# A change to a kernel

A Trainium2 kernel in raw Bass. Each change is traced through the code before it is run; then its result is given, and at the end why.

## The inputs

From the reference program:

~~~python
D_MODEL = 1024
BATCH = 1
SEQ = 512
DEPTH = 1
CHUNK = 64
EPS = 1e-6
NEG_INF = -1e30
CONV_CH = 512
CONV_K = 31
N_Q_HEADS = 8
N_KV_HEADS = 2
HEAD_DIM = 64
Q_GROUP = N_Q_HEADS // N_KV_HEADS
ATTN_WIDTH = N_Q_HEADS * HEAD_DIM
KV_WIDTH = N_KV_HEADS * HEAD_DIM
WINDOW = 128
WINDOW_CHUNKS = WINDOW // CHUNK
BAND = WINDOW_CHUNKS * CHUNK
N_BRANCH = 2
OFF_CONV = 0
OFF_Q = OFF_CONV + 2 * CONV_CH
OFF_K = OFF_Q + ATTN_WIDTH
OFF_V = OFF_K + KV_WIDTH
OFF_GATE = OFF_V + KV_WIDTH
IN_COLS = OFF_GATE + N_BRANCH * D_MODEL
PEER_HEADS = 8
PEER_NKEYS = 128
PEER_N = PEER_NKEYS * PEER_NKEYS
PEER_QDIM = 256
PEER_HALF = PEER_QDIM // 2
PEER_TOPK = 16
PEER_BLOCK = 128
N_MOD = 6
kernel_name = "hybrid_conv_swa_peer_block"
_drawn_inputs = setup_inputs
def setup_inputs(seed: int = 0) -> dict:
    key = jax.random.key(seed)
    ks = jax.random.split(key, 24)
    f32 = jnp.float32
    nrm = lambda k, shape, sc: jax.random.normal(k, shape, f32) * sc
    return {
        "x": nrm(ks[0], (BATCH, SEQ, D_MODEL), 1.0),
        "c": nrm(ks[1], (BATCH, D_MODEL), 1.0),
        "w_ada": nrm(ks[2], (DEPTH, D_MODEL, N_MOD * D_MODEL), D_MODEL ** -0.5),
        "b_ada": nrm(ks[3], (DEPTH, N_MOD * D_MODEL), 0.02),
        "g_norm1": 1.0 + nrm(ks[4], (DEPTH, D_MODEL), 0.02),
        "w_in": nrm(ks[5], (DEPTH, D_MODEL, IN_COLS), D_MODEL ** -0.5),
        "w_dw": nrm(ks[6], (DEPTH, CONV_K, CONV_CH), CONV_K ** -0.5),
        "b_dw": nrm(ks[7], (DEPTH, CONV_CH), 0.02),
        "ln_g": 1.0 + nrm(ks[8], (DEPTH, CONV_CH), 0.02),
        "ln_b": nrm(ks[9], (DEPTH, CONV_CH), 0.02),
        "w_conv_out": nrm(ks[10], (DEPTH, CONV_CH, D_MODEL), CONV_CH ** -0.5),
        "w_attn_out": nrm(ks[11], (DEPTH, ATTN_WIDTH, D_MODEL), ATTN_WIDTH ** -0.5),
        "attn_sinks": nrm(ks[12], (DEPTH, N_Q_HEADS), 0.5),
        "w_out": nrm(ks[13], (DEPTH, D_MODEL, D_MODEL), D_MODEL ** -0.5),
        "g_norm2": 1.0 + nrm(ks[14], (DEPTH, D_MODEL), 0.02),
        "w_pq": nrm(ks[15], (DEPTH, D_MODEL, PEER_HEADS * PEER_QDIM), D_MODEL ** -0.5),
        "sub_keys": nrm(ks[16], (DEPTH, PEER_HEADS, 2, PEER_NKEYS, PEER_HALF), PEER_HALF ** -0.5),
        "peer_u": nrm(ks[17], (DEPTH, PEER_N, D_MODEL), D_MODEL ** -0.5),
        "peer_v": nrm(ks[18], (DEPTH, PEER_N, D_MODEL), PEER_TOPK ** -0.5),
        "g_final": 1.0 + nrm(ks[19], (D_MODEL,), 0.02),
    }
def setup_inputs(seed=0):
    import zlib
    import numpy as np
    out = dict(_drawn_inputs(seed))
    spreads = {}
    factors = {'b_ada': 2.745,
     'g_norm1': 5.462,
     'b_dw': 6.081,
     'ln_g': 27.589,
     'ln_b': 27.118,
     'attn_sinks': 8.0,
     'g_norm2': 16.569,
     'g_final': 7.839}
    for name, (base, spread) in spreads.items():
        noise = np.random.default_rng([zlib.crc32(name.encode()), seed]).standard_normal(out[name].shape)
        drawn = base * np.exp(spread * noise) if base else spread * noise
        out[name] = jnp.asarray(drawn.astype(out[name].dtype))
    for name, factor in factors.items():
        out[name] = (out[name] * factor).astype(out[name].dtype)
    return out
~~~

## The kernel

This version passes the check below. Parts that the changes do not touch are left out, as marked.

~~~python
import math
import numpy as np
import concourse.bass as bass
from concourse import mybir
from contextlib import ExitStack
P = 128
D = 1024
T = 512
KT = D // P
TB = T // P
CT = 4
TAPS = 31
HEADS = 8
HD = 64
PAIRS = HEADS // 2
KEYS = 256
PH = 8
NK = 128
TOPK = 16
SLOTS = PH * TOPK
ROWBUF = 8
EPS = 1e-6
# ... lines 23 to 30 stand in the diff
N_RMS1 = 0
N_CONV = 1
N_QKV = N_CONV + 2 * CT
N_LN = N_QKV + 6
N_PROJ = N_LN + 2
N_WOUT = N_PROJ + 2 * KT
N_RMS2 = N_WOUT + KT
N_PQ = N_RMS2 + 1
N_TOK = N_PQ + 2 * PH
# ... lines 40 to 46 stand in the diff
    with ExitStack() as ctx:
        def sb(name, shape, dt=f32):
            return ctx.enter_context(nc.sbuf_tensor(name, shape, dt))
        def sem(name):
            return ctx.enter_context(nc.semaphore(name))
        big = sb("big", [P, 4 * D * 4])
        wring = big[:, 0:8 * D].rearrange("p (s j k c) -> p s j k c", s=4, j=2, k=KT)
        hT = big[:, 8 * D:12 * D].rearrange("p (k t) -> p k t", k=KT)
        nT = big[:, 12 * D:16 * D].rearrange("p (k t) -> p k t", k=KT)
        mid = sb("mid", [P, 6 * D])
# ... lines 57 to 59 left out
        bias = low[:, 2 * D:4 * D].rearrange("p (h k) -> p h k", k=KEYS)
        aring = low[:, :].rearrange("p (s c) -> p s c", s=4)
        colv = sb("colv", [P, 208])
        rowv = sb("rowv", [P, HEADS + D])
        ident = sb("ident", [P, P])
        ones = sb("ones", [P, P])
        eps = sb("eps", [P, 1])
# ... lines 67 to 79 stand in the diff
        nmx = sb("nmx", [P, 2, 2])
        mx = sb("mx", [P, 2, 2])
        rs = sb("rs", [P, 2, 2])
        es = sb("es", [P, 2, 2])
        den = sb("den", [P, 2, 2])
        rden = sb("rden", [P, 2, 2])
        dot1 = sb("dot1", [P, ROWBUF])
        dots = sb("dots", [P, SLOTS])
        act_w = sb("act_w", [P, SLOTS])
        islot = sb("islot", [P, ROWBUF], i32)
# ... lines 90 to 95 stand in the diff
        front = ExitStack()
        gates = front.enter_context(nc.sbuf_tensor("gates", [P, 2 * KT, T], f32))
        PADT = T + TAPS - 1
        WORK = CT * PADT + CT * T + 2 * T + PAIRS * T + T
        W = front.enter_context(nc.sbuf_tensor("work", [P, WORK], f32))
        u = W[:, 0:CT * PADT].rearrange("p (m t) -> p m t", m=CT)
# ... lines 102 to 112 left out
        As = sb("As", [P, 2, 2, DT], f32r)
        Us = sb("Us", [P, 2, 2, D], f32r)
        Vs = sb("Vs", [P, 2, 2, D], f32r)
# ... lines 116 to 119 left out
        gfin = rowv[:, HEADS:HEADS + D]
# ... lines 121 to 130 left out
        eight = lambda o: att[:, o:o + TB * 2 * TOPK]
        vals, vidx = (eight(o).rearrange("p (b s k) -> p b s k", b=TB, s=2) for o in (0, 128))
        vidf = [eight(o).rearrange("p (b s k) -> p b s k", b=TB, s=2) for o in (256, 384)]
        posa = eight(512).rearrange("p (s b k) -> p s b k", b=TB, s=2).bitcast(u32)
        best, pos, seg, low4, sh, mask, c15 = (
# ... lines 136 to 155 stand in the diff
        small_here = sem("small_here")
        x_here = sem("x_here")
# ... lines 158 to 164 left out
        consts = sem("consts")
        cond_ready = sem("cond_ready")
        tile_done = sem("tile_done")
        bank_free = [sem(f"bank_free{b}") for b in range(BANKS)]
# ... lines 169 to 171 left out
        scaled = sem("scaled")
# ... lines 173 to 180 left out
        dve_turn = sem("dve_turn")
        y_ready, yc_ready, yn_ready, silu_ready = sem("y_ready"), sem("yc_ready"), sem("yn_ready"), sem("silu_ready")
# ... lines 183 to 185 left out
        pool_step = sem("pool_step")
        sm_in, sm_exp = sem("sm_in"), sem("sm_exp")
# ... lines 188 to 194 stand in the diff
        gel_ready, a_ready, ahi_ready, alo_ready = (sem(f"{w}_ready") for w in ("gel", "a", "ahi", "alo"))
        idx_ready = sem("idx_ready")
        slot_copied, pool_turn = sem("slot_copied"), sem("pool_turn")
        row_here = [sem(f"row_here{b}") for b in range(ROWBUF)]
# ... lines 199 to 201 left out
        def freed(eng, n):
            eng.wait_ge(bank_free[n % BANKS], n // BANKS + 1)
        block = ctx.enter_context(nc.Block())
        @block.sync
        def _(sp):
            sp.dma_start(colv[:, :], cols).then_inc(small_here, 16)
            def load_round(r, wait):
                for s in range(4):
                    if wait:
                        sp.wait_ge(pair_begun, r * 4 + s - 2)
# ... lines 212 to 214 left out
            def load_ada(g, wait):
                for e in range(4):
                    if wait:
                        sp.wait_ge(ada_used, g * 4 + e - 3)
# ... lines 219 to 221 left out
            sp.dma_start(hT, xT).then_inc(x_here, 16)
# ... lines 223 to 225 left out
            sp.dma_start(mid[:, :], wqkv).then_inc(qkvw_here, 16)
            with sp.Fori(2 * KT // 4, MODS * KT // 4) as g:
                load_ada(g, True)
            sp.dma_start(ident[:, :], identd).then_inc(late_here, 16)
            sp.dma_start(rowv[:, :], rows).then_inc(late_here, 16)
            sp.wait_ge(ada_used, MODS * KT)
            sp.dma_start(bias, biasd).then_inc(late_here, 16)
# ... lines 233 to 265 stand in the diff
            for e in range(2):
                sp.wait_ge(out_done[e], 16 * TB // 2)
        @block.gpsimd
        def _(pool):
            nc.gpsimd.memset(ones[:, :], 1.0).then_inc(consts, 1)
            nc.gpsimd.memset(eps[:, :], EPS).then_inc(consts, 1)
            nc.gpsimd.memset(u[:, :, 0:TAPS - 1], 0.0).then_inc(consts, 1)
            nc.gpsimd.iota(iotan[:, :], pattern=[[1, NK]], base=0, channel_multiplier=0,
                           allow_small_or_imprecise_dtypes=True).then_inc(consts, 1)
            for k in range(KT):
# ... lines 276 to 281 stand in the diff
                for e in range(2):
                    n = [e * STEPS]
                    h = h2 * 2 + e
                    def pstep(ins):
# ... lines 286 to 288 left out
                        nc.gpsimd.sem_inc(pool_turn, 1)
                    pool.wait_ge(pos_ready, h + 1)
                    for half, dst in enumerate((isel, jsel)):
# ... lines 292 to 297 left out
                        i = nc.gpsimd.tensor_tensor(dst[:, :, bass.ds(h, 1), :].rearrange("p b a k -> p b (a k)"),
                                                    x[:, :, :, 0], x[:, :, :, 1], ALU.add)
                        if half == 0:
# ... lines 301 to 306 stand in the diff
                        pool.wait_ge(row_used, k0 + (r0 - ROWBUF + s + 1))
                    nc.gpsimd.tensor_copy(islot[:, s:s + 1], eidx[:, bass.ds(k0 + s, 1)]).then_inc(slot_copied, 1)
                    pool.wait_ge(slot_copied, k0 + (r0 + s + 1))
                    nc.gpsimd.sem_inc(pool_turn, 1)
                    nc.gpsimd.indirect_dma_start(
# ... lines 312 to 318 stand in the diff
            with pool.Fori(0, SLOTS // ROWBUF) as group:
                fetch(pv, group * ROWBUF, SLOTS, True)
        @block.tensor
        def _(pe):
            def bank(n):
                if n >= BANKS:
                    pe.wait_ge(bank_free[n % BANKS], n // BANKS)
                return ps[:, n % BANKS, :]
            def column_sums(n, sq0, count):
                o = bank(n)
                for k in range(count):
                    pe.wait_ge(sq_ready, sq0 + k + 1)
                    mm = nc.tensor.matmul(o, ones[:, :], sq[:, (sq0 + k) % 2, :], start=(k == 0), stop=(k == count - 1))
                    mm.then_inc(sq_used if k < count - 1 else tile_done, 1)
# ... lines 333 to 344 left out
            pe.wait_ge(consts, 1)
# ... lines 346 to 387 left out
            def att_out(a):
                b, m = divmod(a, PAIRS)
                tiles = (1,) if b == 0 else (0, 1)
# ... lines 391 to 441 left out
            with pe.Fori(0, 2) as r:
                for s in range(4):
# ... lines 444 to 449 left out
                    pe.wait_ge(bank_free[(N_PQ + 2 * s) % BANKS], r * 2 + (N_PQ + 2 * s) // BANKS + 1)
                    pe.wait_ge(bank_free[(N_PQ + 2 * s + 1) % BANKS], r * 2 + (N_PQ + 2 * s + 1) // BANKS + 1)
# ... lines 452 to 476 left out
            for q, src in enumerate((isel, jsel, gw)):
                o = bank(N_LIST + q)
                for b in range(DB):
                    mm = nc.tensor.transpose(o[:, b * P:(b + 1) * P],
                                             src[:, b + 1, :, :].rearrange("p h k -> p (h k)"), ident[:, :])
                mm.then_inc(tile_done, 1)
# ... lines 483 to 527 stand in the diff
            act.wait_ge(small_here, 16)
            f(cond[:, :], ccol, ACT.Silu).then_inc(cond_ready, 1)
            def squares(src, n0, used, count, need):
                for k in range(count):
                    need(k)
                    if k >= 2:
                        act.wait_ge(sq_used, used + k - 1)
# ... lines 535 to 541 stand in the diff
                    act.wait_ge(scaled, stage * KT + k + 1)
                    f(nT[:, k, :], nT[:, k, :], ACT.Identity, scale=coef[:, stage, k:k + 1],
                      bias=mod[:, shift0 + k:shift0 + k + 1]).then_inc(n_ready, 1)
            act.wait_ge(x_here, 16)
            squares(lambda k: hT[:, k, :], 0, 0, KT, lambda k: None)
            act.wait_ge(consts, 3)
# ... lines 548 to 550 left out
            for m in range(CT):
# ... lines 552 to 555 left out
                f(sg[:, m % 2, :], ps[:, n % BANKS, :], ACT.Sigmoid).then_inc(bank_free[n % BANKS], 1)
            for j in range(6):
                n = N_QKV + j
                act.wait_ge(tile_done, n + 1)
                dst = (qT[:, j, :] if j < 4 else kT[:, :] if j == 4 else
                       vtok[:, :, :].rearrange("p b d -> p (b d)"))
                f(dst, ps[:, n % BANKS, :], ACT.Copy, scale=HD ** -0.5 if j < 4 else 1.0
                  ).then_inc(bank_free[n % BANKS], 1)
            def att_evac(a):
# ... lines 565 to 568 left out
                f(view(ptsb[:, a % 2, :, :].rearrange("p c q -> p (c q)")), view(PT_B), ACT.Copy).then_inc(pt_ready, 1)
# ... lines 570 to 590 left out
            squares(lambda k: y[:, k, :], KT, KT - 1, CT, lambda k: act.wait_ge(yc_ready, k + 1))
            root(N_LN + 1, CT * P)
            for m in range(CT):
                act.wait_ge(yn_ready, m + 1)
                f(y[:, m, :], y[:, m, :], ACT.Silu, scale=ln_g[:, m:m + 1], bias=ln_b[:, m:m + 1]).then_inc(silu_ready, 1)
# ... lines 596 to 599 left out
            for k in range(KT):
                act.wait_ge(n_ready, KT + k + 1)
                f(xs[:, 0, k, :], nT[:, k, P:T], ACT.Copy).then_inc(xhi_ready, 1)
            nc.scalar.sem_inc(sc_ready, 1)
            nc.scalar.sem_inc(sc_free, 2)
            with act.Fori(0, PH // 2) as h2:
                h = h2 * 2
                for e in range(2):
                    for half in range(2):
                        n0 = N_PQ + 2 * e + half
                        act.wait_ge(tile_done, h * 2 + n0 + 1)
                        f(qh[:, e, half, :], ps[:, n0 % BANKS, :], ACT.Copy).then_inc(bank_free[n0 % BANKS], 1)
                    act.wait_ge(sc_done, h + e + 1)
                    act.wait_ge(sc_free, h + e + 1)
                    for c in range(2):
                        i = f(sc[:, e, 4 * c:4 * c + 4, :].rearrange("p r n -> p (r n)"), ps[:, 4 + c, :], ACT.Copy)
                    i.then_inc(sc_ready, 1)
            act.wait_ge(sm_in, 1)
            f(gw[:, :, :, :], gw[:, :, :, :], ACT.Exp).then_inc(sm_exp, 1)
# ... lines 619 to 625 stand in the diff
                f(g2row[:, half * T:(half + 1) * T], ps[:, n % BANKS, :], ACT.Copy).then_inc(bank_free[n % BANKS], 1)
            for q in range(3):
# ... lines 628 to 674 stand in the diff
                act.wait_ge(y_sq, b + 1)
                f(sstd[:, b:b + 1], ssum[:, b:b + 1], ACT.Sqrt, bias=eps[:, 0:1], scale=1.0 / D).then_inc(y_std, 1)
        @block.vector
        def _(dve):
            v = nc.vector
            count = [0]
            def step(ins):
                count[0] += 1
                ins.then_inc(dve_step, 1)
            def settled():
                dve.wait_ge(dve_step, count[0])
# ... lines 686 to 697 stand in the diff
            dve.wait_ge(cond_ready, 1)
            def modulation(q):
                for k in range(KT):
# ... lines 701 to 709 left out
                    else:
                        i.then_inc(macc_ready, 1)
                        dve.wait_ge(macc_ready, q + 1)
                        v.sem_inc(ada_used, 1)
# ... lines 714 to 719 left out
            v.scalar_tensor_tensor(coef[:, 0, :], mod[:, KT:2 * KT], 1.0, g1, ALU.add, ALU.mult).then_inc(mod_ready, 1)
            dve.wait_ge(consts, 4)
            for m in range(CT):
# ... lines 723 to 726 left out
                v.tensor_tensor(u[:, m, TAPS - 1:PADT], ps[:, n % BANKS, :], sg[:, m % 2, :], ALU.mult
                                ).then_inc(bank_free[n % BANKS], 1)
# ... lines 729 to 780 left out
                for k in range(2 * a, min(2 * a + 2, TAPS)):
                    conv_tap(k)
# ... lines 783 to 799 stand in the diff
                    dve.wait_ge(gates_ready, 4)
                dve.wait_ge(tile_done, n + 2)
                v.tensor_tensor(gates[:, d, :], ps[:, n % BANKS, :], gates[:, d, :], ALU.mult
                                ).then_inc(bank_free[n % BANKS], 1)
                v.tensor_tensor(gates[:, KT + d, :], ps[:, (n + 1) % BANKS, :], gates[:, KT + d, :], ALU.mult
                                ).then_inc(bank_free[(n + 1) % BANKS], 1)
# ... lines 806 to 809 left out
            for d in range(KT):
                n = N_WOUT + d
                dve.wait_ge(tile_done, n + 1)
                v.scalar_tensor_tensor(hT[:, d, :], ps[:, n % BANKS, :], mod[:, 2 * KT + d:2 * KT + d + 1], hT[:, d, :],
                                       ALU.mult, ALU.add).then_inc(bank_free[n % BANKS], 1)
# ... lines 815 to 823 left out
            def hsettled(h, e, k):
                dve.wait_ge(dve_step, h * k + base + per[0])
                v.sem_inc(dve_turn, 1)
# ... lines 827 to 911 left out
            v.tensor_tensor(gv, gv, gsum[:, :].unsqueeze(2).broadcast_to([P, TB * PH, TOPK]), ALU.mult
                            ).then_inc(list_in, 1)
            v.scalar_tensor_tensor(eidx[:, :], isel[:, 0, :, :].rearrange("p h k -> p (h k)"), float(NK),
                                   jsel[:, 0, :, :].rearrange("p h k -> p (h k)"), ALU.mult, ALU.add
# ... lines 916 to 922 stand in the diff
                                    lists[:, 1, bass.ds(it * 16 + 4 * c, 4)].unsqueeze(2).broadcast_to([P, 4, NK]),
                                    ALU.is_equal)
                    for t in range(4):
                        tok = it * 16 + 4 * c + t
# ... lines 927 to 950 stand in the diff
                v.tensor_tensor_reduce(out=row[:, s, :], in0=row[:, s, :], in1=n_tok, scale=1.0, scalar=0.0,
                                       op0=ALU.mult, op1=ALU.add, accum_out=dot1[:, s:s + 1]).then_inc(row_used, 1)
            def dots_out(g):
                dve.wait_ge(row_used, g * ROWBUF + ROWBUF)
                v.tensor_copy(dots[:, bass.ds(g * ROWBUF, ROWBUF)], dot1[:, :]).then_inc(dots_ready, 1)
                dve.wait_ge(dots_ready, g + 1)
            def add_row(g, s):
                dve.wait_ge(row_here[s], (g + 1) * 16)
                dve.wait_ge(row_used, g * ROWBUF + (s - 1))
# ... lines 960 to 999 stand in the diff
                step(v.tensor_tensor(yout[:, b % 2, :], src, g2row, ALU.mult))
                settled()
                v.tensor_tensor(yout[:, b % 2, :], yout[:, b % 2, :], h_tok[:, b, :], ALU.add).then_inc(y_sum, 1)
                dve.wait_ge(y_std, b + 1)
                step(v.reciprocal(srstd[:, b:b + 1], sstd[:, b:b + 1]))
# ... lines 1005 to 1016 left out
def tiles(w):
    n = w.shape[1] // P
    return w.reshape(-1, P, n, P).transpose(2, 1, 0, 3).reshape(n, P, -1)
def kernel(x, c, w_ada, b_ada, g_norm1, w_in, w_dw, b_dw, ln_g, ln_b, w_conv_out, w_attn_out, attn_sinks, w_out,
# ... lines 1021 to 1024 left out
    A = np.asarray
# ... lines 1026 to 1030 left out
    stream = np.concatenate([conv, tiles(w_in[:, 1792:3840]), tiles(np.concatenate([A(w_conv_out)[0], w_ao])),
                             tiles(A(w_out)[0]), tiles(A(w_pq)[0])])
    stream = np.ascontiguousarray(stream.reshape(ROUNDS * 4, 2, P, -1).transpose(0, 2, 1, 3).reshape(ROUNDS * 4, P, -1))
    wqkv = tiles(np.concatenate([w_q, w_in[:, 1536:1792]], 1)).transpose(1, 0, 2).reshape(P, -1)
    col = lambda a: A(a).reshape(-1, P).T
# ... lines 1036 to 1048 stand in the diff
    nc = _bacc.Bacc("TRN2", target_bir_lowering=False, num_devices=1)
# ... lines 1050 to 1055 stand in the diff
~~~

## The check

Each version is built for the chip and then run in the instruction-level simulator with its race detector on. The run must end, and the outputs must be finite and agree with the reference within bounds. A version can fail by a data race, a semaphore race, a deadlock, NaN or inf, wrong values, a read of memory that it has not written, or a refusal by the build. The simulator fills memory that was never written with NaN and refuses most reads of bytes that still belong to an earlier tile.

## Change 1, to the kernel above

~~~diff
--- before.py
+++ after.py
@@ -23,8 +23,13 @@
 DB = TB - 1
 DT = DB * P
 XT = NK
-HT = 64
+HT = 32
 PIECES = DT // HT
+PRING = 3
+EARLY = XT // 8
+BODY = 16
+LATE = BODY - BODY // 8
+TURNS = XT // BODY
 R_CONV, R_GATE, R_PROJ, R_WOUT, R_PQ, ROUNDS = 0, 1, 3, 4, 5, 7
 MODS = 6
 CAND = 65
@@ -40,7 +45,7 @@
 N_G2 = N_TOK + 2 * TB + 2
 N_LIST = N_G2 + 2
 BANKS = 4
-def build(nc, stream, wada, wqkv, skT, xT, cols, rows, biasd, identd, puT, pu, pv, gmat, out):
+def build(nc, stream, wada, wqkv, skT, xT, cols, rows, biasd, identd, puT, pu, pv, gmat, hsave, out):
     f32, f32r, i32, u32 = mybir.dt.float32, mybir.dt.float32r, mybir.dt.int32, mybir.dt.uint32
     ALU, ACT, AX = mybir.AluOpType, mybir.ActivationFunctionType, mybir.AxisListType
     NEG = -3.0e38
@@ -67,13 +72,13 @@
         cond = sb("cond", [P, KT])
         mod = sb("mod", [P, 6 * KT])
         coef = sb("coef", [P, 2, KT])
-        sq = sb("sq", [P, 2, T])
-        std = sb("std", [P, T])
-        rstd = sb("rstd", [P, T])
+        stats = sb("stats", [P, 2 * T])
+        std, rstd = stats[:, 0:T], stats[:, T:2 * T]
         nsink = sb("nsink", [P, HEADS])
         attnT = sb("attnT", [P, PAIRS, T])
-        vtok = sb("vtok", [P, TB, P])
-        att = sb("att", [P, 5 * T])
+        att = sb("att", [P, 8 * T])
+        vtok = att[:, 5 * T:6 * T].rearrange("p (b d) -> p b d", b=TB)
+        sq = att[:, 6 * T:8 * T].rearrange("p (a t) -> p a t", a=2)
         ssb = att[:, 0:2 * T].rearrange("p (r e k) -> p r e k", r=2, e=2)
         pexp = att[:, 2 * T:4 * T].rearrange("p (r e k) -> p r e k", r=2, e=2)
         ptsb = sb("ptsb", [P, 2, 4, P])
@@ -90,6 +95,7 @@
         eidx = sb("eidx", [P, SLOTS], i32)
         gsum = sb("gsum", [P, TB * PH])
         iotan = sb("iotan", [P, NK])
+        zeros = sb("zeros", [P, P])
         ssum = sb("ssum", [P, TB])
         sstd = sb("sstd", [P, TB])
         srstd = sb("srstd", [P, TB])
@@ -136,20 +142,22 @@
             att[:, 768 + q * 64:768 + (q + 1) * 64].rearrange("p (b k) -> p b k", b=TB) for q in range(7))
         vidx, pos, seg, low4, sh, mask, c15 = (a.bitcast(u32) for a in (vidx, pos, seg, low4, sh, mask, c15))
         diag = sq[:, :, :].rearrange("p a (q c) -> p (a q) c", c=P)
+        h_out = mid[:, 2 * D:6 * D]
         h_tok = mid[:, 0:4 * D].rearrange("p (b d) -> p b d", b=TB)
-        n_tok = mid[:, 4 * D:5 * D]
-        g2row = mid[:, 5 * D:6 * D]
-        piece = big[:, :].rearrange("p (a i t) -> p a i t", a=2, i=NK)
+        n_tok = ptsb[:, :, :, :].rearrange("p a b c -> p (a b c)")
+        g2row = stats[:, :]
+        early = mid[:, 0:EARLY * DT].rearrange("p (n t) -> p n t", n=EARLY)
+        piece = big[:, 4 * D:16 * D].rearrange("p (a i t) -> p a i t", a=PRING, i=NK)
         ohj = low[:, 0:2 * D].rearrange("p (s j) -> p s j", j=NK)
         ohi = low[:, 2 * D:4 * D].rearrange("p (s j) -> p s j", j=NK)
         lists = att[:, 0:3 * DT].rearrange("p (q t) -> p q t", q=3)
-        uraw = big[:, 0:4 * D].rearrange("p (s a f) -> p s a f", s=2, a=2)
+        uraw = big[:, 0:2 * D].rearrange("p (s f) -> p s f", s=2)
         vraw = big[:, 4 * D:8 * D].rearrange("p (s a f) -> p s a f", s=2, a=2)
         row = big[:, 8 * D:16 * D].rearrange("p (s f) -> p s f", f=D)
         acc = low[:, 0:2 * D].rearrange("p (a d) -> p a d", a=2)
         yout = low[:, 2 * D:4 * D].rearrange("p (a d) -> p a d", a=2)
-        graw = att[:, 0:4 * DT].rearrange("p (s h a t) -> p s h a t", s=2, h=PIECES, a=2)
-        gel = att[:, 4 * DT:6 * DT].rearrange("p (s t) -> p s t", s=2)
+        graw = att[:, 0:8 * DT].rearrange("p (s h a t) -> p s h a t", s=2, h=PIECES, a=4)
+        gel = att[:, 8 * DT:10 * DT].rearrange("p (s t) -> p s t", s=2)
         ps = ctx.enter_context(nc.psum_tensor("ps", [P, 8, 512], f32))
         PT_B, O_B = ps[:, 6, :], ps[:, 7, :]
         MOD = ps[:, 7, 0:6 * KT]
@@ -188,7 +196,8 @@
         list_in = sem("list_in")
         xhi_ready, xlo_ready = sem("xhi_ready"), sem("xlo_ready")
         oh_ready, oh_used, g_taken = sem("oh_ready"), sem("oh_used"), sem("g_taken")
-        piece_out, piece_free = sem("piece_out"), sem("piece_free")
+        piece_out = [sem(f"piece_out{k}") for k in range(PRING)]
+        h_saved, h_here = sem("h_saved"), sem("h_here")
         u_here, v_here, g_here = ([sem(f"{w}_here{e}") for e in range(2)] for w in "uvg")
         uhi_ready, ulo_ready, vhi_ready, vlo_ready = (sem(f"{w}_ready") for w in ("uhi", "ulo", "vhi", "vlo"))
         u_done, v_done = sem("u_done"), sem("v_done")
@@ -233,33 +242,55 @@
             sp.dma_start(skw, skT).then_inc(late_here, 16)
             with sp.Fori(1, ROUNDS) as r:
                 load_round(r, True)
-            with sp.Fori(0, DB) as b:
-                for e in range(2):
-                    sp.wait_ge(g_taken, b * 32 + 16 * (e + 1) + 4)
-                    sp.dma_start(gmat[bass.ds(b * 2 + e, 1), :, :].rearrange("a p f -> (a p) f"),
-                                 piece[:, e, :, :].rearrange("p i t -> p (i t)")).then_inc(piece_out, 16)
-                    sp.wait_ge(piece_out, b * 32 + 16 * (e + 1))
-                    sp.sem_inc(piece_free, 1)
-            def load_experts(g, first):
-                for e in range(2):
-                    q = g * 2 + e
-                    if not first:
-                        sp.wait_ge(ulo_ready, q * 2 - 2)
-                    sp.dma_start(uraw[:, e, :, :].rearrange("p a f -> p (a f)"),
-                                 puT[bass.ds(q, 1), :, :].rearrange("a p f -> (a p) f")).then_inc(u_here[e], 16)
-                    if not first:
-                        sp.wait_ge(a_ready, q * 2 - 2)
-                    sp.dma_start(graw[:, e, :, :, :].rearrange("p h a t -> p h (a t)"),
-                                 gmat[:, :, bass.ds(q * 2 * HT, 2 * HT)].rearrange("h p f -> p h f")
-                                 ).then_inc(g_here[e], 16)
-                    if not first:
-                        sp.wait_ge(vlo_ready, q * 2 - 2)
-                    sp.dma_start(vraw[:, e, :, :],
-                                 pv[bass.ds(q * 2 * P, 2 * P), :].rearrange("(a p) f -> p a f", p=P)
-                                 ).then_inc(v_here[e], 16)
-            load_experts(0, True)
-            with sp.Fori(1, XT // 4) as g:
-                load_experts(g, False)
+            for w in range(2 * TB - 4, 2 * TB):
+                freed(sp, N_TOK + w)
+            sp.dma_start(hsave, h_out).then_inc(h_saved, 16)
+            def load_u(n, e, wait=True):
+                if wait:
+                    sp.wait_ge(ulo_ready, n - 1)
+                sp.dma_start(uraw[:, e, :], puT[bass.ds(n, 1), :, :].rearrange("a p f -> (a p) f")
+                             ).then_inc(u_here[e], 16)
+            for n in range(2):
+                load_u(n, n, False)
+            def piece_to_dram(r, k):
+                sp.wait_ge(g_taken, r * 24 + 8 * (k + 1) + 4)
+                sp.dma_start(gmat[bass.ds(r * PRING + k, 1), :, :].rearrange("a p f -> (a p) f"),
+                             piece[:, k, :, :].rearrange("p i t -> p (i t)")).then_inc(piece_out[k], 16)
+            with sp.Fori(0, PIECES // PRING) as r:
+                load_u(r * 4 + 2, 0)
+                load_u(r * 4 + 3, 1)
+                piece_to_dram(r, 0)
+                load_u(r * 4 + 4, 0)
+                piece_to_dram(r, 1)
+                load_u(r * 4 + 5, 1)
+                piece_to_dram(r, 2)
+            def load_v(g, e):
+                sp.wait_ge(vlo_ready, g * BODY + 2 * e + 2)
+                sp.dma_start(vraw[:, e % 2, :, :],
+                             pv[bass.ds((g * BODY + 2 * e) * P, 2 * P), :].rearrange("(a p) f -> p a f", p=P)
+                             ).then_inc(v_here[e % 2], 16)
+            def load_g(g, q):
+                sp.wait_ge(a_ready, g * BODY + 4 * q + 4)
+                sp.dma_start(graw[:, q % 2, :, :, :].rearrange("p h a t -> p h (a t)"),
+                             gmat[:, :, bass.ds((g * BODY + 4 * q) * HT, 4 * HT)].rearrange("h p f -> p h f")
+                             ).then_inc(g_here[q % 2], 16)
+            def load_turn(g, last=False):
+                i = 0
+                for e in range(BODY // 2):
+                    if e % 2 == 0:
+                        load_g(g, e // 2)
+                    load_v(g, e)
+                    for _ in range(1 if e % 4 == 3 else 2):
+                        if not (last and i >= LATE - 2):
+                            load_u(g * LATE + (EARLY + 2 + i), i % 2)
+                        i += 1
+            for k in range(PRING):
+                sp.wait_ge(piece_out[k], 16 * (PIECES // PRING + 1))
+            with sp.Fori(0, TURNS - 1) as g:
+                load_turn(g)
+            sp.wait_ge(alo_ready, 8 * (-(-4 * D // DT)) + 3)
+            sp.dma_start(h_tok, hsave.rearrange("p (b d) -> p b d", b=TB)).then_inc(h_here, 16)
+            load_turn(TURNS - 1, True)
             for b in range(TB):
                 sp.wait_ge(y_out, b + 1)
                 sp.dma_start(out[b * P:(b + 1) * P, :], yout[:, b % 2, :]).then_inc(out_done[b % 2], 16)
@@ -276,6 +307,7 @@
                 pool.wait_ge(xhi_ready, k + 1)
                 nc.gpsimd.tensor_tensor(xs[:, 1, k, :], nT[:, k, P:T], xs[:, 0, k, :].bitcast(f32), ALU.subtract
                                         ).then_inc(xlo_ready, 1)
+            nc.gpsimd.memset(zeros[:, :], 0.0).then_inc(consts, 1)
             nc.gpsimd.sem_inc(sel_free, 1)
             STEPS = 9
             with pool.Fori(0, PH // 2) as h2:
@@ -301,6 +333,15 @@
                             pstep(i)
                         else:
                             i.then_inc(sel_free, 1)
+            def rest_early(n, e):
+                pool.wait_ge(uhi_ready, n + 1)
+                nc.gpsimd.sem_inc(pool_turn, 1)
+                nc.gpsimd.tensor_tensor(Us[:, e, 1, :], uraw[:, e, :], Us[:, e, 0, :].bitcast(f32), ALU.subtract
+                                        ).then_inc(ulo_ready, 1)
+            with pool.Fori(0, EARLY // 2) as n2:
+                for e in range(2):
+                    rest_early(n2 * 2 + e, e)
+            rest_early(EARLY, 0)
             def fetch(table, k0, r0, wait):
                 for s in range(ROWBUF):
                     if wait:
@@ -312,7 +353,8 @@
                         out=row[:, s, :], out_offset=None, in_=table,
                         in_offset=bass.IndirectOffsetOnAxis(ap=islot[:, s:s + 1], axis=0)).then_inc(row_here[s], 16)
             pool.wait_ge(idx_ready, 1)
-            pool.wait_ge(piece_out, 16 * PIECES)
+            for k in range(PRING):
+                pool.wait_ge(piece_out[k], 16 * (PIECES // PRING + 1))
             fetch(pu, 0, 0, False)
             with pool.Fori(1, SLOTS // ROWBUF) as group:
                 fetch(pu, group * ROWBUF, 0, True)
@@ -483,45 +525,52 @@
             for q in range(3):
                 freed(pe, N_LIST + q)
             nc.tensor.sem_inc(oh_used, 4)
-            with pe.Fori(0, PIECES * 4) as it:
-                for c in range(4):
-                    pe.wait_ge(oh_ready, it * 4 + c + 1)
-                    pe.wait_ge(g_taken, it * 4 + c + 1)
-                    for t in range(4):
-                        mm = nc.tensor.matmul(ps[:, c, t * P:(t + 1) * P], ohj[:, 4 * c + t, :], ohi[:, 4 * c + t, :],
-                                              start=True, stop=True)
-                    mm.then_inc(oh_used, 1)
-            def hidden(n, e, first):
+            def hidden(n, e):
                 pe.wait_ge(ulo_ready, n + 1)
-                if not first:
-                    pe.wait_ge(gel_ready, n - 1)
+                pe.wait_ge(gel_ready, n + 1)
                 for k in range(KT):
                     hi, lo = (Us[:, e, w, k * P:(k + 1) * P] for w in range(2))
                     for a, b in ((hi, 0), (hi, 1), (lo, 0)):
                         mm = nc.tensor.matmul(ps[:, 6 + e, 0:DT], a, xs[:, b, k, :],
                                               start=(k == 0 and a is hi and b == 0), stop=(k == KT - 1 and a is lo))
                 mm.then_inc(u_done, 1)
-            def output(n, e, first=False, last=False):
-                pe.wait_ge(alo_ready, n + 1)
-                pe.wait_ge(vlo_ready, n + 1)
+            pe.wait_ge(xlo_ready, KT)
+            with pe.Fori(0, PIECES // PRING) as it:
+                for i in range(24):
+                    c = i % 4
+                    pe.wait_ge(oh_ready, it * 24 + i + 1)
+                    pe.wait_ge(g_taken, it * 24 + i + 1)
+                    for t in range(4):
+                        mm = nc.tensor.matmul(ps[:, c, t * P:(t + 1) * P], ohj[:, 4 * c + t, :], ohi[:, 4 * c + t, :],
+                                              start=True, stop=True)
+                    mm.then_inc(oh_used, 1)
+                    if i % 6 == 2:
+                        hidden(it * 4 + i // 6, i // 6 % 2)
+            def output(o, e, last=False):
+                pe.wait_ge(alo_ready, o + (1 + 3))
+                pe.wait_ge(vlo_ready, o + (1 + 4))
                 for b in range(DB):
                     hi, lo = (As[:, e, w, b * P:(b + 1) * P] for w in range(2))
                     for a, w in ((hi, 0), (hi, 1), (lo, 0)):
                         for half in range(2):
                             mm = nc.tensor.matmul(ps[:, 2 * b + half, :], a, Vs[:, e, w, half * T:(half + 1) * T],
-                                                  start=(first and a is hi and w == 0), stop=(last and a is lo))
+                                                  start=False, stop=(last and a is lo))
                 mm.then_inc(v_done, 1)
-            pe.wait_ge(xlo_ready, KT)
-            pe.wait_ge(g_taken, PIECES * 16 + 4)
-            for n in range(4):
-                hidden(n, n % 2, n < 2)
-                if n:
-                    output(n - 1, (n - 1) % 2, first=n == 1)
-            with pe.Fori(1, XT // 4) as g:
-                for c in range(4):
-                    hidden(g * 4 + c, c % 2, False)
-                    output(g * 4 + (c - 1), (c - 1) % 2)
-            output(XT - 1, (XT - 1) % 2, last=True)
+            def dense_turn(g, last=False):
+                for d in range(BODY):
+                    nxt = d + 1
+                    if nxt % 8 != 7 and not (last and nxt == BODY):
+                        i = nxt - nxt // 8
+                        hidden(g * LATE + (EARLY + i), i % 2)
+                    output(g * BODY + d, d % 2, last and d == BODY - 1)
+            hidden(EARLY, 0)
+            pe.wait_ge(g_taken, PIECES * 8 + 4)
+            pe.wait_ge(consts, 5)
+            for b in range(2 * DB):
+                nc.tensor.matmul(ps[:, b, :], zeros[:, :], gfin[:, 0:T], start=True, stop=False)
+            with pe.Fori(0, TURNS - 1) as g:
+                dense_turn(g)
+            dense_turn(TURNS - 1, True)
         @block.scalar
         def _(act):
             f = nc.scalar.activation
@@ -535,7 +584,7 @@
                     f(sq[:, (n0 + k) % 2, :], src(k), ACT.Square).then_inc(sq_ready, 1)
             def root(n, count):
                 act.wait_ge(tile_done, n + 1)
-                f(std[:, :], ps[:, n % BANKS, :], ACT.Sqrt, bias=eps[:, 0:1], scale=1.0 / count
+                f(std, ps[:, n % BANKS, :], ACT.Sqrt, bias=eps[:, 0:1], scale=1.0 / count
                   ).then_inc(bank_free[n % BANKS], 1)
             def modulate(stage, shift0):
                 for k in range(KT):
@@ -619,7 +668,8 @@
             for w in range(2 * TB + 2):
                 n = N_TOK + w
                 act.wait_ge(tile_done, n + 1)
-                f(mid[:, w * T:(w + 1) * T], ps[:, n % BANKS, :], ACT.Copy).then_inc(bank_free[n % BANKS], 1)
+                dst, q = (h_out, w) if w < 2 * TB else (n_tok, w - 2 * TB)
+                f(dst[:, q * T:(q + 1) * T], ps[:, n % BANKS, :], ACT.Copy).then_inc(bank_free[n % BANKS], 1)
             for half in range(2):
                 n = N_G2 + half
                 act.wait_ge(tile_done, n + 1)
@@ -628,47 +678,61 @@
                 n = N_LIST + q
                 act.wait_ge(tile_done, n + 1)
                 f(lists[:, q, :], ps[:, n % BANKS, 0:DT], ACT.Copy).then_inc(bank_free[n % BANKS], 1)
+            def round_u(n, e, g):
+                act.wait_ge(u_here[e], g * 16 + 16)
+                act.wait_ge(u_done, n + 1)
+                f(Us[:, e, 0, :], uraw[:, e, :], ACT.Copy).then_inc(uhi_ready, 1)
             act.wait_ge(xlo_ready, KT)
+            nc.scalar.sem_inc(u_done, 2)
+            nc.scalar.sem_inc(gel_ready, 2)
+            round_u(0, 0, 0)
             nc.scalar.sem_inc(g_taken, 4)
-            nc.scalar.sem_inc(piece_free, 2)
-            with act.Fori(0, DB) as b:
-                for e in range(2):
-                    act.wait_ge(piece_free, b * 2 + e + 1)
-                    with act.Fori(0, 4) as q:
-                        for c in range(4):
-                            act.wait_ge(oh_used, b * 32 + q * 4 + (16 * e + c + 1 + 4))
-                            f(piece[:, e, :, bass.ds(q * 16 + 4 * c, 4)].rearrange("p i t -> p t i"),
-                              ps[:, c, :].rearrange("p (t i) -> p t i", t=4), ACT.Copy).then_inc(g_taken, 1)
-            def round_u(n, slot, a, g, first):
-                act.wait_ge(u_here[slot], (g + 1) * 16)
-                if not first:
-                    act.wait_ge(u_done, n - 1)
-                f(Us[:, a, 0, :], uraw[:, slot, a, :], ACT.Copy).then_inc(uhi_ready, 1)
-            def take(n, slot, a, g, first):
-                act.wait_ge(u_done, n + 1)
-                if not first:
-                    act.wait_ge(alo_ready, n - 1)
-                f(gel[:, a, :], ps[:, 6 + a, 0:DT], ACT.Gelu).then_inc(gel_ready, 1)
-                act.wait_ge(v_here[slot], (g + 1) * 16)
-                if not first:
-                    act.wait_ge(v_done, n - 1)
-                f(Vs[:, a, 0, :], vraw[:, slot, a, :], ACT.Copy).then_inc(vhi_ready, 1)
-            for n in range(4):
-                round_u(n, n // 2, n % 2, 0, n < 2)
-                if n:
-                    take(n - 1, (n - 1) // 2, (n - 1) % 2, 0, n <= 2)
-            def dense_steps(g):
-                for c in range(4):
-                    round_u(g * 4 + c, c // 2, c % 2, g, False)
-                    m = (c - 1) % 4
-                    take(g * 4 + (c - 1), m // 2, m % 2, g - 1 if c == 0 else g, False)
-            with act.Fori(1, XT // 8 + 1) as g:
-                dense_steps(g)
+            for k in range(PRING):
+                nc.scalar.sem_inc(piece_out[k], 16)
+            act.wait_ge(h_saved, 16)
+            with act.Fori(0, PIECES // PRING) as it:
+                for i in range(24):
+                    c, k = i % 4, i // 8
+                    if i % 6 == 1:
+                        j = i // 6
+                        round_u(it * 4 + (j + 1), (j + 1) % 2, it * 2 + (j + 1) // 2)
+                    if i % 8 == 0:
+                        act.wait_ge(piece_out[k], it * 16 + 16)
+                    act.wait_ge(oh_used, it * 24 + (i + 1 + 4))
+                    f(piece[:, k, :, i % 8 * 4:i % 8 * 4 + 4].rearrange("p i t -> p t i"),
+                      ps[:, c, :].rearrange("p (t i) -> p t i", t=4), ACT.Copy).then_inc(g_taken, 1)
+                    if i % 6 == 2:
+                        j = i // 6
+                        act.wait_ge(u_done, it * 4 + (j + 1 + 2))
+                        f(early[:, bass.ds(it * 4 + j, 1), :].rearrange("p a t -> p (a t)"), ps[:, 6 + j % 2, 0:DT],
+                          ACT.Gelu).then_inc(gel_ready, 1)
+            nc.scalar.sem_inc(alo_ready, 3)
+            nc.scalar.sem_inc(v_done, 2)
+            nc.scalar.sem_inc(vlo_ready, 4)
+            nc.scalar.sem_inc(a_ready, 8)
+            def dense_turn(g, last=False):
+                for d in range(BODY):
+                    o = g * BODY + d
+                    nxt = d + 1
+                    if nxt % 8 != 7 and not (last and nxt == BODY):
+                        i = nxt - nxt // 8
+                        round_u(g * LATE + (EARLY + i), i % 2, g * (LATE // 2) + (EARLY + i) // 2)
+                    if d % 8 != 7:
+                        i = d - d // 8
+                        act.wait_ge(u_done, g * LATE + (EARLY + i + 1 + 2))
+                        before = 3 if d % 8 < 2 else 2
+                        act.wait_ge(alo_ready, o + (1 + 3 - before))
+                        f(gel[:, i % 2, :], ps[:, 6 + i % 2, 0:DT], ACT.Gelu).then_inc(gel_ready, 1)
+                    act.wait_ge(v_here[d // 2 % 2], g * (BODY * 4) + (d // 4 + 1) * 16)
+                    act.wait_ge(v_done, o + 1)
+                    f(Vs[:, d % 2, 0, :], vraw[:, d // 2 % 2, d % 2, :], ACT.Copy).then_inc(vhi_ready, 1)
+            with act.Fori(0, TURNS // 2) as g:
+                dense_turn(g)
             act.wait_ge(dots_ready, SLOTS // ROWBUF)
             f(act_w[:, :], dots[:, :], ACT.Gelu).then_inc(gelu_ready, 1)
-            with act.Fori(XT // 8 + 1, XT // 4) as g:
-                dense_steps(g)
-            take(XT - 1, 1, 1, XT // 4 - 1, False)
+            with act.Fori(TURNS // 2, TURNS - 1) as g:
+                dense_turn(g)
+            dense_turn(TURNS - 1, True)
             for b in range(TB):
                 act.wait_ge(y_sum, b + 1)
                 f(row[:, 0, :], yout[:, b % 2, :], ACT.Square, accum_out=ssum[:, b:b + 1]).then_inc(y_sq, 1)
@@ -686,12 +750,12 @@
             def scale_rows(stage):
                 n = N_RMS2 if stage else N_RMS1
                 freed(dve, n)
-                step(v.reciprocal(rstd[:, :], std[:, :]))
+                step(v.reciprocal(rstd, std))
                 settled()
                 for k in range(KT):
                     if stage and k == 0:
                         dve.wait_ge(gate_done, 2 * KT)
-                    v.tensor_tensor(nT[:, k, :], hT[:, k, :], rstd[:, :], ALU.mult).then_inc(scaled, 1)
+                    v.tensor_tensor(nT[:, k, :], hT[:, k, :], rstd, ALU.mult).then_inc(scaled, 1)
             def take_mod(done, c0, c1):
                 dve.wait_ge(mod_done, done)
                 return v.tensor_tensor(mod[:, c0:c1], MOD[:, c0:c1], b_ada[:, c0:c1], ALU.add)
@@ -783,17 +847,17 @@
             att_norm(TB * PAIRS - 1)
             dve.wait_ge(y_ready, CT)
             dve.wait_ge(tile_done, N_LN + 1)
-            v.tensor_scalar(rstd[:, :], ps[:, N_LN % BANKS, :], 1.0 / (CT * P), None, ALU.mult
+            v.tensor_scalar(rstd, ps[:, N_LN % BANKS, :], 1.0 / (CT * P), None, ALU.mult
                             ).then_inc(bank_free[N_LN % BANKS], 1)
             freed(dve, N_LN)
             for m in range(CT):
-                v.tensor_tensor(y[:, m, :], y[:, m, :], rstd[:, :], ALU.subtract).then_inc(yc_ready, 1)
+                v.tensor_tensor(y[:, m, :], y[:, m, :], rstd, ALU.subtract).then_inc(yc_ready, 1)
             freed(dve, N_LN + 1)
-            step(v.reciprocal(rstd[:, :], std[:, :]))
+            step(v.reciprocal(rstd, std))
             settled()
             dve.wait_ge(yc_ready, CT)
             for m in range(CT):
-                v.tensor_tensor(y[:, m, :], y[:, m, :], rstd[:, :], ALU.mult).then_inc(yn_ready, 1)
+                v.tensor_tensor(y[:, m, :], y[:, m, :], rstd, ALU.mult).then_inc(yn_ready, 1)
             for d in range(KT):
                 n = N_PROJ + 2 * d
                 if d == 0:
@@ -916,7 +980,7 @@
                                    ).then_inc(idx_ready, 1)
             for q in range(3):
                 freed(dve, N_LIST + q)
-            with dve.Fori(0, PIECES * 4) as it:
+            with dve.Fori(0, DT // 16) as it:
                 for c in range(4):
                     dve.wait_ge(oh_used, it * 4 + c + 1)
                     v.tensor_tensor(ohj[:, 4 * c:4 * c + 4, :], iotan[:, :].unsqueeze(1).broadcast_to([P, 4, NK]),
@@ -927,24 +991,30 @@
                         i = v.tensor_scalar(ohi[:, 4 * c + t, :], iotan[:, :], lists[:, 0, bass.ds(tok, 1)],
                                             lists[:, 2, bass.ds(tok, 1)], ALU.is_equal, ALU.mult)
                     i.then_inc(oh_ready, 1)
-            def rest_u(n, slot, a, first):
+            def rest_u(n, e):
                 dve.wait_ge(uhi_ready, n + 1)
-                v.tensor_tensor(Us[:, a, 1, :], uraw[:, slot, a, :], Us[:, a, 0, :].bitcast(f32), ALU.subtract
+                v.tensor_tensor(Us[:, e, 1, :], uraw[:, e, :], Us[:, e, 0, :].bitcast(f32), ALU.subtract
                                 ).then_inc(ulo_ready, 1)
-            def weigh(n, slot, a, g, first):
-                dve.wait_ge(gel_ready, n + 1)
-                dve.wait_ge(g_here[slot], (g + 1) * 16)
-                ga = gel[:, a, :].rearrange("p (h t) -> p h t", h=PIECES)
-                v.tensor_tensor(ga, ga, graw[:, slot, :, a, :], ALU.mult).then_inc(a_ready, 1)
-                if not first:
-                    dve.wait_ge(v_done, n - 1)
-                dve.wait_ge(a_ready, n + 1)
-                v.tensor_copy(As[:, a, 0, :], gel[:, a, :]).then_inc(ahi_ready, 1)
-                dve.wait_ge(ahi_ready, n + 1)
-                v.tensor_tensor(As[:, a, 1, :], gel[:, a, :], As[:, a, 0, :].bitcast(f32), ALU.subtract
+            def weigh(g, d):
+                o, a = g * BODY + d, d % 2
+                if d % 8 == 7:
+                    act_t = early[:, bass.ds(g * 2 + d // 8, 1), :].rearrange("p a t -> p (a t)")
+                else:
+                    i = d - d // 8
+                    dve.wait_ge(gel_ready, g * LATE + (EARLY + i + 1 + 2))
+                    act_t = gel[:, i % 2, :]
+                dve.wait_ge(g_here[d // 4 % 2], g * 32 + (d // 8 + 1) * 16)
+                ga = act_t.rearrange("p (h t) -> p h t", h=PIECES)
+                v.tensor_tensor(ga, ga, graw[:, d // 4 % 2, :, d % 4, :], ALU.mult).then_inc(a_ready, 1)
+                dve.wait_ge(v_done, o + 1)
+                dve.wait_ge(a_ready, o + (1 + 8))
+                v.sem_inc(dve_turn, 1)
+                v.tensor_copy(As[:, a, 0, :], act_t).then_inc(ahi_ready, 1)
+                dve.wait_ge(ahi_ready, o + 1)
+                v.tensor_tensor(As[:, a, 1, :], act_t, As[:, a, 0, :].bitcast(f32), ALU.subtract
                                 ).then_inc(alo_ready, 1)
-                dve.wait_ge(vhi_ready, n + 1)
-                v.tensor_tensor(Vs[:, a, 1, :], vraw[:, slot, a, :], Vs[:, a, 0, :].bitcast(f32), ALU.subtract
+                dve.wait_ge(vhi_ready, o + 1)
+                v.tensor_tensor(Vs[:, a, 1, :], vraw[:, d // 2 % 2, d % 2, :], Vs[:, a, 0, :].bitcast(f32), ALU.subtract
                                 ).then_inc(vlo_ready, 1)
             def dot(g, s):
                 dve.wait_ge(row_here[s], (g + 1) * 16)
@@ -960,40 +1030,34 @@
                 v.scalar_tensor_tensor(acc[:, s % 2, :], row[:, s, :],
                                        act_w[:, bass.ds(g * ROWBUF + (s - SLOTS), 1)],
                                        acc[:, s % 2, :], ALU.mult, ALU.add).then_inc(row_used, 1)
-            for n in range(4):
-                rest_u(n, n // 2, n % 2, n < 2)
-                if n:
-                    weigh(n - 1, (n - 1) // 2, (n - 1) % 2, 0, n <= 2)
-            half_way = XT // 8
-            with dve.Fori(1, half_way + 1) as g:
-                for c in range(4):
-                    rest_u(g * 4 + c, c // 2, c % 2, False)
-                    dot(g - 1, 2 * c)
-                    m = (c - 1) % 4
-                    weigh(g * 4 + (c - 1), m // 2, m % 2, g - 1 if c == 0 else g, False)
-                    dot(g - 1, 2 * c + 1)
-                dots_out(g - 1)
+            def dense_turn(g, rows, last=False):
+                for d in range(BODY):
+                    nxt = d + 1
+                    if nxt % 8 != 7 and not (last and nxt == BODY):
+                        i = nxt - nxt // 8
+                        rest_u(g * LATE + (EARLY + i), i % 2)
+                    weigh(g, d)
+                    for s in (2 * (d % 4), 2 * (d % 4) + 1):
+                        rows(g * 4 + d // 4, s)
+                    if rows is dot and d % 4 == 3:
+                        dots_out(g * 4 + d // 4)
+            with dve.Fori(0, TURNS // 2) as g:
+                dense_turn(g, dot)
             step(v.memset(acc[:, 0, :], 0.0))
             step(v.memset(acc[:, 1, :], 0.0))
             dve.wait_ge(gelu_ready, 1)
             step(v.tensor_tensor(act_w[:, :], act_w[:, :], gw[:, 0, :, :].rearrange("p h k -> p (h k)"), ALU.mult))
             settled()
-            with dve.Fori(half_way + 1, XT // 4) as g:
-                for c in range(4):
-                    rest_u(g * 4 + c, c // 2, c % 2, False)
-                    add_row(g - 1, 2 * c)
-                    m = (c - 1) % 4
-                    weigh(g * 4 + (c - 1), m // 2, m % 2, g - 1 if c == 0 else g, False)
-                    add_row(g - 1, 2 * c + 1)
-            weigh(XT - 1, 1, 1, XT // 4 - 1, False)
-            for s in range(ROWBUF):
-                add_row(XT // 4 - 1, s)
+            with dve.Fori(TURNS // 2, TURNS - 1) as g:
+                dense_turn(g, add_row)
+            dense_turn(TURNS - 1, add_row, True)
             dve.wait_ge(row_used, 2 * SLOTS)
             step(v.tensor_tensor(acc[:, 0, :], acc[:, 0, :], acc[:, 1, :], ALU.add))
             settled()
+            dve.wait_ge(h_here, 16)
             for b in range(TB):
                 if b == 1:
-                    dve.wait_ge(v_done, XT)
+                    dve.wait_ge(v_done, XT + 2)
                 src = acc[:, 0, :] if b == 0 else ps[:, 2 * b - 2:2 * b, :].rearrange("p h d -> p (h d)")
                 if b >= 2:
                     dve.wait_ge(out_done[b % 2], 16 * (b // 2))
@@ -1036,13 +1100,14 @@
     cols = np.concatenate([col(b_ada), col(g_norm1), col(g_norm2), col(b_dw), col(ln_g), col(ln_b),
                            A(w_dw)[0].T.reshape(CT, P, TAPS).transpose(1, 0, 2).reshape(P, -1), col(c)], 1)
     rows = np.broadcast_to(np.concatenate([A(attn_sinks)[0][pair], A(g_final)])[None], (P, HEADS + D))
+    hidden_order = [n for n in range(XT) if n % 8 == 7] + [n for n in range(XT) if n % 8 != 7]
     arrays = {
         "stream": stream, "wada": A(w_ada)[0].reshape(KT, P, MODS, D).transpose(2, 0, 1, 3).reshape(MODS * KT, P, D),
         "wqkv": wqkv,
         "skT": A(sub_keys)[0].reshape(2 * PH, NK, P).transpose(2, 0, 1),
         "xT": A(x)[0].T.reshape(KT, P, T).transpose(1, 0, 2),
         "cols": cols, "rows": rows, "biasd": slope_bias(), "identd": np.eye(P, dtype=np.float32),
-        "puT": tiles(A(peer_u)[0].T).reshape(XT // 2, 2, P, D).transpose(0, 2, 1, 3).reshape(XT // 2, P, -1),
+        "puT": tiles(A(peer_u)[0].T)[hidden_order],
         "pu": A(peer_u)[0], "pv": A(peer_v)[0],
     }
     arrays = {k: np.ascontiguousarray(a) for k, a in arrays.items()}
@@ -1050,6 +1115,7 @@
     aps = [nc.dram_tensor(k, a.shape, _mybir.dt.from_np(a.dtype), kind="ExternalInput").ap() for k, a in arrays.items()]
     out = nc.dram_tensor("out", (T, D), _mybir.dt.float32, kind="ExternalOutput").ap()
     gmat = nc.dram_tensor("gmat", (PIECES, P, NK * HT), _mybir.dt.float32, kind="Internal").ap()
-    build(nc, *aps, gmat, out)
+    hsave = nc.dram_tensor("hsave", (P, TB * D), _mybir.dt.float32, kind="Internal").ap()
+    build(nc, *aps, gmat, hsave, out)
     r = _run(nc, [arrays], core_ids=[0])
     return r.results[0]["out"].reshape(1, T, D)
~~~

### Trace

1. Hunks in order.
- Constants: HT 32, PIECES 12, PRING 3, EARLY 16, BODY 16, LATE 14, TURNS 8.
- `hsave` is added to DRAM.
- `sq` and `vtok` move into `att` (8T); `std`/`rstd` become `stats`; `zeros` is new.
- `h_out` is mid[2D:6D], `n_tok` is `ptsb`, `g2row` is `stats`, `early` is mid, `piece` is big[4D:16D], and `uraw`, `graw` and `gel` are reshaped.
- Semaphores: `piece_out[3]`, `h_saved`, `h_here`; `piece_free` goes.
- SP: save h, load u during the pieces, new load turns, reload h.
- Pool: `zeros`, `rest_early` for n = 0..16, new `piece_out` waits.
- PE: `hidden` inside the piece loop, zeroing matmuls on banks 0-5, turns of 16.
- ACT: `round_u`, early Gelu, primes of `u_done`, `gel_ready`, `piece_out`, `alo_ready`, `v_done`, `vlo_ready`, `a_ready`.
- DVE: `rest_u`, `weigh`, turns, `h_here`.
- Host: `hidden_order`, `puT`, `hsave`.

2. Shapes. `piece` is 3·128·32 = 12288 = 12D. `early` is 16·384 = 6144 = 6D. `graw` is 2·12·4·32 = 3072 = 8·DT, and `gel` ends at 3840 of 4096. `ptsb` has 1024 elements, as `n_tok` needs. In space, `att` gains 6 KiB, `sq` and `vtok` give back 6 KiB, and `zeros` adds 512 bytes. All views fit.

3. Saving h. SP waits `freed` for tiles 62..65, banks 2, 3, 0, 1, so all eight copies into `h_out` are complete. ACT waits `h_saved` 16 before the first `early` write. The reload waits `alo_ready` 91. h_tok spans 4096 floats, hence early slots 0..10; slot 10 is consumed at o = 87, where the primed count is 87+1+3 = 91. It matches. Whether some left-out view of mid[4D:6D] lives until tile 62 cannot be seen.

4. The piece loop. Four trips of 24 evacuations give 96, and DVE makes 24·4 = 96. PE waits `g_taken` at j+1 with 4 primed, so bank c is free after evacuation j-4. SP waits r·24+8(k+1)+4: piece (0,0) at 12, the last at 72+24+4 = 100. ACT waits `piece_out[k]` at it·16+16: 16 is the prime, 32 the first DMA. The final waits use 80 = 16·5. Each ring slot has one DMA in flight, so partial counts cannot mix. The Trainium skill says a DMA semaphore should be dedicated and zero at first DMA use; the prime of 16 departs from that, but it precedes every DMA through `g_taken`, so the counts stay determined.

5. Primes by ACT on other engines' semaphores. Could PE raise `u_done` before the prime of 2? `hidden(0)` needs `ulo_ready` 1, which needs `uhi_ready` 1 from `round_u(0, 0, 0)`, issued after the prime. For `alo_ready`, `v_done` and `vlo_ready`, DVE's first `weigh` waits `g_here[0]`, whose DMA waits `a_ready` 4, the last prime. Those are ordered.

6. Early u flow. `round_u(n)` waits `u_done` n+1, meaning hidden n-2. ACT does n = 1..4 in trip 0 (i = 1, 7, 13, 19) and n = 13..16 in trip 3. PE does `hidden` 0..3 at i = 2, 8, 14, 20, and 12..15 in the last trip, then `hidden(EARLY, 0)`. Pool does 0..15 in its loop and then `rest_early(EARLY, 0)`, n = 16. No cycle appears: each hidden needs only round, remainder and early Gelu work issued at or before the same i.

7. Who raises `ulo_ready`? Pool raises it for n = 0..16, DVE for n = 17 on. Is Pool's increment for 16 ordered before DVE's for 17?
- DVE's first dense instruction is `rest_u(g * LATE + (EARLY + i), i % 2)` with g = 0, i = 1, waiting `uhi_ready` 18.
- That comes from ACT's `round_u(17, 1, 8)`, which waits `u_here[1]` 144 and `u_done` 18.
- `u_done` 18 is the prime 2 plus hiddens 0..15. Hidden 16 is not among them.
- `u_here[1]` 144 is load 17, which SP issues after `ulo_ready` 16, that is remainders 0..15.
- Pool's remainder 16 waits `uhi_ready` 17 only, and nothing on the path to DVE's remainder 17 waits for it.

8. Other possible edges: ACT's last evacuation waits `oh_used` for PE's product i = 23, issued before `hidden(EARLY, 0)`. DVE ends the one-hot loop with `oh_used` and `oh_ready` only. Pool's `fetch` comes after remainder 16, but DVE meets `row_here` in `dot`, after `rest_u(17)`. `weigh(0, 0)` also follows `rest_u(17)`. No edge closes it.

9. Which waits are affected? PE's `hidden(EARLY, 0)` has `pe.wait_ge(ulo_ready, n + 1)`, 17. Sixteen Pool increments plus either Pool's 16 or DVE's 17 meet it. If DVE's arrives first, PE reads Us[0,1] while Pool still writes it. SP's `load_u(18, 0)` also waits 17, and could overwrite uraw slot 0 while Pool reads it. In usual timing Pool is earlier (its trigger is at i = 19, DVE's after i = 23), so values would likely be right, but a detector following orderings has two unordered increments on one wait.

10. The dense turns. `load_g` needs 4G+4 with 8 primed: slot G-2 released. `load_v` needs 2E+2 with 4 primed. `g_here` rises 32 and `v_here` 64 per turn, as the waits assume. The u loads per turn are 7+7 = 14, and the last turn stops at i = 11, n = 127. Output waits o+4 and o+5 match primes 3 and 4. The final `v_done` is 130. `hidden_order` puts n%8 = 7 first, matching d%8 == 7 reading `early[2g + d//8]`.

11. Zeroing. `start=True` on banks 0-5 follows `g_taken` 100, so every piece evacuation has finished; `consts` 5 covers `zeros`. `gfin` is a loaded finite row; PE's wait for it lies in unprinted lines. Later outputs with `start=False` accumulate onto set bits.

12. Weighing. Buffers, counts and queue orders agree nearly everywhere. The one flaw found is the handover of `ulo_ready` from Pool to DVE at 16/17: the wait for 17 can be met by either. It exists in the graph on every schedule. The prime on `piece_out` and hidden aliases in mid are weaker doubts. The forecast is a semaphore race at the first dense turn.

Verdict before the run: it fails with a semaphore race (chance of passing: 30 in 100).

### Result

The version failed with a semaphore race.

~~~text
SemaphoreRace: DVE (I-6518) increments semaphore 175:ulo_ready from 17 to 18 and is not ordered after PE (I-2477)'s wait for it >= 17, which can be met by Pool (I-757) (incremented it to 17) and also by this update: on hardware the wait may pass after either.
~~~

## Trying a fix

Steps 7 to 9 found this fault. `rest_early(EARLY, 0)` is Pool (I-757)'s rise to 17. DVE (I-6518)'s rise to 18 in `rest_u` waits for no such thing, so PE (I-2477)'s `hidden(EARLY, 0)` wait for 17 can count either. DVE needs one wait for Pool's last remainder.

~~~diff
--- before.py
+++ after.py
@@ -1042,4 +1042,5 @@
                     if rows is dot and d % 4 == 3:
                         dots_out(g * 4 + d // 4)
+            dve.wait_ge(ulo_ready, EARLY + 1)
             with dve.Fori(0, TURNS // 2) as g:
                 dense_turn(g, dot)
~~~

DVE's first increment now follows all 17 of Pool's, so PE's and SP's waits for 17 count Pool's alone. Pool's remainder 16 needs only `uhi_ready` 17, which needs hiddens up to 14, so the new wait closes no cycle. Counts and space stay as they are. What remains is a fault in the dense turns or the reload of h that this early stop hid; the recounted turns agree. Chance of passing: 82 in 100.

The patched version passed the check.

The run confirms that with DVE held until Pool's 17 remainders are counted, no race is left on `ulo_ready`, and that the turns, the reload of h and the values pass; the patched version was not run on a chip. The patch cures the fault. It gives up the overlap of DVE's remainder 17 with Pool's remainder 16 and keeps the rest of the change. The printed code shows no second place to mend.

## Why change 1 failed

For a wait for at least a count, an increment that the wait did not count is safe when it is ordered after the wait, or after the increments that the wait counted; it races when it is ordered after neither and can meet the wait in place of one that the wait counted. The message reports that DVE's increment is not ordered after PE's wait and that either engine's update can meet that wait.

Before the change the printed lines raise `ulo_ready` from DVE alone, in `rest_u`, so each increment followed the last by queue order.

No version was run on a chip. There, with DVE first, PE could read `Us[:, 0, 1, :]` while Pool writes it, and `load_u(18, 0)` could overwrite `uraw` under Pool. Queue order on either engine does not prevent this: the engines have separate streams ordered only by semaphores, as the Trainium skill states on its page "Trainium Architecture — The Big Picture".

The trace in hindsight. Step 7 decided it, step 8 rightly found no other edge, and step 9 named the wait that the message names. These three hold. These counts agree with the printed code: 91 for the reload, 100 for `g_taken`, 80 for `piece_out`, n = 127 for the last load, 130 for the final `v_done`. The patched version keeps the `piece_out` prime and the `mid` aliases, which settles those doubts for the simulator only. Step 3 left open a view of `mid`, and step 11 PE's wait for `gfin`; both rest on left-out lines.

To carry over. When one counting semaphore passes from one engine's increments to another's, check, for each wait that the first engine's increments should meet, that the second engine's first increment is ordered after that wait or after the increments that it should count; peeled work between the two loops is the place to look.
